# A change to a kernel

A Trainium2 kernel in Tile. Each change is traced through the code before it is run; then its result is given, and at the end why.

## The inputs

From the reference program:

~~~python
D_MODEL = 1024
BATCH = 1
SEQ = 128
DEPTH = 1
DEC_BATCH = 1
DEC_SEQ = 1024
PAST_LEN = 128
GRID_W = 64
D_RNN = 1024
N_LRU_HEADS = 4
LRU_HEAD_DIM = D_RNN // N_LRU_HEADS
LRU_C = 8.0
CONV_W = 4
CONV_LEFT = 2
CONV_RIGHT = 1
D_FNET = 512
N_FNET_GROUPS = 8
FNET_GROUP_DIM = D_FNET // N_FNET_GROUPS
N_IN = 2 * D_RNN + D_FNET + 2 * D_MODEL
D_FF = ((8 * D_MODEL + 3 * 256 - 1) // (3 * 256)) * 256
EPS = 1e-6
kernel_name = "hybrid_rglru_fnet_diffusion_step"
_drawn_inputs = setup_inputs
def setup_inputs(seed: int = 0) -> dict:
    key = jax.random.key(seed)
    ks = jax.random.split(key, 26)
    f32 = jnp.float32
    nrm = lambda k, s, sc: jax.random.normal(k, s, f32) * sc
    u = jax.random.uniform(ks[15], (DEPTH, 2, D_RNN), f32, minval=0.9, maxval=0.999)
    a0 = u ** (1.0 / LRU_C)
    lru_lambda = jnp.log(a0) - jnp.log1p(-a0)
    return {
        "x_prompt": nrm(ks[0], (BATCH, SEQ, D_MODEL), 1.0),
        "x_sample": nrm(ks[1], (DEC_BATCH, DEC_SEQ, D_MODEL), 1.0),
        "state_lru": nrm(ks[2], (DEC_BATCH, DEPTH, 2, D_RNN), 0.5),
        "c": nrm(ks[3], (DEC_BATCH, D_MODEL), 1.0),
        "c_ctx": nrm(ks[4], (D_MODEL,), 1.0),
        "norm1_g": 1.0 + nrm(ks[5], (DEPTH, D_MODEL), 0.02),
        "norm2_g": 1.0 + nrm(ks[6], (DEPTH, D_MODEL), 0.02),
        "ada_w": nrm(ks[7], (DEPTH, D_MODEL, 6 * D_MODEL), 0.02),
        "ada_b": nrm(ks[8], (DEPTH, 6 * D_MODEL), 0.02),
        "w_in": nrm(ks[9], (DEPTH, D_MODEL, N_IN), D_MODEL ** -0.5),
        "b_in": nrm(ks[10], (DEPTH, N_IN), 0.02),
        "conv_w": nrm(ks[11], (DEPTH, CONV_W, D_RNN), CONV_W ** -0.5),
        "conv_b": nrm(ks[12], (DEPTH, D_RNN), 0.02),
        "lru_wa": nrm(ks[13], (DEPTH, 2, N_LRU_HEADS, LRU_HEAD_DIM, LRU_HEAD_DIM), LRU_HEAD_DIM ** -0.5),
        "lru_ba": nrm(ks[14], (DEPTH, 2, D_RNN), 0.02),
        "lru_wx": nrm(ks[16], (DEPTH, 2, N_LRU_HEADS, LRU_HEAD_DIM, LRU_HEAD_DIM), LRU_HEAD_DIM ** -0.5),
        "lru_bx": nrm(ks[17], (DEPTH, 2, D_RNN), 0.02),
        "lru_lambda": lru_lambda,
        "w_lru_out": nrm(ks[18], (DEPTH, D_RNN, D_MODEL), D_RNN ** -0.5),
        "w_fnet_out": nrm(ks[19], (DEPTH, D_FNET, D_MODEL), D_FNET ** -0.5),
        "w_out": nrm(ks[20], (DEPTH, D_MODEL, D_MODEL), D_MODEL ** -0.5),
        "ffn_w_in": nrm(ks[21], (DEPTH, D_MODEL, 2 * D_FF), D_MODEL ** -0.5),
        "ffn_w_out": nrm(ks[22], (DEPTH, D_FF, D_MODEL), D_FF ** -0.5),
        "final_g": 1.0 + nrm(ks[23], (D_MODEL,), 0.02),
    }
def setup_inputs(seed=0):
    import zlib
    import numpy as np
    out = dict(_drawn_inputs(seed))
    spreads = {}
    factors = {'norm1_g': 4.608, 'norm2_g': 7.801, 'lru_ba': 8.0, 'lru_bx': 7.469, 'final_g': 2.907}
    for name, (base, spread) in spreads.items():
        noise = np.random.default_rng([zlib.crc32(name.encode()), seed]).standard_normal(out[name].shape)
        drawn = base * np.exp(spread * noise) if base else spread * noise
        out[name] = __import__('jax').numpy.asarray(drawn.astype(out[name].dtype))
    for name, factor in factors.items():
        out[name] = (out[name] * factor).astype(out[name].dtype)
    return out
~~~

## The kernel

This version passes the check below. Parts that the changes do not touch are left out, as marked.

~~~python
import math
import sys
from contextlib import ExitStack
import numpy as np
import concourse.bass as bass
import concourse.tile as tile
from concourse import mybir
from concourse._compat import with_exitstack
F32 = mybir.dt.float32
F32R = mybir.dt.float32r
AF = mybir.ActivationFunctionType
ALU = mybir.AluOpType
PSUM = bass.MemoryType.PSUM
DRAM = bass.MemoryType.DRAM
P = 128
D = 1024
KD = D // P
LAT = 1024
CTX = 128
T = LAT + CTX
CH = T // 3
H = T // 2
HC = H // 2
NPRE = 6
# ... lines 25 to 34 left out
_VECS = [("n1g", 8), ("n2g", 8), ("fg", 8), ("b_in", 36), ("cw", 32), ("cb", 8), ("ba", 16), ("bx", 16),
         ("lam", 16), ("st", 16), ("ada_b", 48), ("c", 16)]
# ... lines 37 to 42 left out
class Step:
    def __init__(self, t, pe, post=None, pieces=(), pre=None, before=None, quiet=False):
        self.t, self.pe, self.post, self.pieces, self.pre, self.before = t, pe, post, list(pieces), pre, before
        self.quiet, self.after = quiet, None
        self.cap = 3 - max(1, len(self.pieces))
@with_exitstack
def kernel_body(ctx: ExitStack, tc: tile.TileContext, xT, vecs, cbc, bfb, ada1, ada2, w_in, w_xf, gatew,
                         w_lru, w_fnet, w_fnq, w_out, w_uv, w_ff, w_ff2, dftc, dftx, identd, y_out, st_out):
    nc = tc.nc
    nc_v, nc_a, nc_p, nc_t, nc_s = nc.vector, nc.scalar, nc.gpsimd, nc.tensor, nc.sync
    cst = ctx.enter_context(tc.tile_pool(name="cst", bufs=1))
    lp = ctx.enter_context(tc.tile_pool(name="lp", bufs=4))
    tp = ctx.enter_context(tc.tile_pool(name="tp", bufs=NT))
    sm = ctx.enter_context(tc.tile_pool(name="sm", bufs=2))
    psa = ctx.enter_context(tc.tile_pool(name="psa", bufs=2, space=PSUM))
    dr = ctx.enter_context(tc.tile_pool(name="dr", bufs=1, space=DRAM))
    pools, open_pools = {}, {}
    def open_pool(key, *defs, **kw):
        for g in reversed(open_pools.pop(key, [])):
            g.__exit__(None, None, None)
        gs = [tc.tile_pool(name=n, bufs=b, reuse_waits="tile", **kw) for n, b in defs]
        for (n, _), g in zip(defs, gs):
            pools[n.rstrip("0123456789")] = g.__enter__()
        open_pools[key] = gs
    def close_pools():
        for key in list(open_pools):
            open_pool(key)
    scope = {"w": 0}
    def scope_w(n):
        scope["w"] = n
        open_pool("w", *([("wraw%d" % n, 4), ("who%d" % n, 5)] if n == 1 else [("wraw%d" % n, 3), ("whl%d" % n, 3)]))
    ctx.enter_context(tc.manual_schedule())
    scope_w(0)
    open_pool("z", ("psz0", 2), space=PSUM)
    held = []
    def live():
        held[:] = [t for t in held if sys.getrefcount(t) > 3]
        return len(held)
    def TT(name, dt=F32, shape=(P, T)):
        t = tp.tile(list(shape), dt, name=name, tag="T")
        held.append(t)
        return t
    def LL(name, shape=(P, T)):
        return lp.tile(list(shape), F32, name=name, tag="L")
    def Z(name="z"):
        return pools["psz"].tile([P, 3, 512], F32, name=name, tag="z")
    def G(name="g"):
        return pools["psg"].tile([P, 2, 512], F32, name=name, tag="g")
    def A(name="a"):
        return psa.tile([P, 512], F32, name=name, tag="a")
    gelu_d = dr.tile([KD, P, T], F32, name="gelu_d")
# ... lines 94 to 100 stand in the diff
    nc_s.dma_start(vec[:], vecs)
    ident = cst.tile([P, P], F32, name="ident")
    nc_s.dma_start(ident[:], identd)
    adaw = {}
    def ada_load(q):
        adaw[q] = []
        for k in range(0, KD, 2):
            t = TT(f"ada{q}_{k}", shape=(P, 2, 512))
            nc_s.dma_start(t[:], ada1[q, k // 2])
            adaw[q].append(t)
    x = []
    def x_load(*ks):
        for k in ks:
            t = TT(f"x{k}")
            nc_s.dma_start(t[:], xT[k])
            x.append(t)
    ada_load(0)
    def V(name, i=0, n=1):
        return vec[:, VOFF[name] + i:VOFF[name] + i + n]
    ones = cst.tile([P, P], F32, name="ones")
    nc_v.memset(ones, 1.0)
    omean = cst.tile([P, 2], F32, name="omean")
    nc_v.memset(omean, 1.0 / D)
    epst = cst.tile([P, 1], F32, name="epst")
    nc_v.memset(epst, EPS)
    stt = cst.tile([P, 16], F32, name="stt")
    s1 = cst.tile([P, 2, 8], F32, name="s1")
    b1 = cst.tile([P, 2, 8], F32, name="b1")
    mods = cst.tile([P, 4, 2, 8], F32, name="mods")
# ... lines 130 to 142 left out
    state = {"dma": 0, "prep": 0}
    raws, hls = {}, {}
    class Item:
        def __init__(self, dma, prep, scope):
            self.dma, self.prep, self.scope = dma, prep, scope
# ... lines 148 to 158 left out
    def piece_prep(i):
        if isinstance(pieces[i], Item):
            hls[i] = pieces[i].prep()
            return
        r = raws.pop(i)
        h = pools["whl"].tile([P, 2, 1024], F32R, name="hl", tag="hl")
        nc_a.copy(h[:, 0], r)
# ... lines 166 to 169 left out
    def advance(dma_to, prep_to):
        end = next((i for i in range(state["prep"], len(pieces)) if scopes[i] != scope["w"]), len(pieces))
        prep_to = min(prep_to, end)
        dma_to = min(dma_to, end)
        while state["prep"] < prep_to:
            if state["dma"] <= state["prep"]:
                piece_dma(state["dma"])
                state["dma"] += 1
            piece_prep(state["prep"])
            state["prep"] += 1
        while state["dma"] < dma_to:
            piece_dma(state["dma"])
            state["dma"] += 1
    woven = []
    def weave():
        for f in woven.pop(0) if woven else ():
            f()
    def mm3(ps, hl, wk, ks, xhi, xlo, first, last):
        for k in ks:
            weave()
# ... lines 190 to 192 left out
            for i, (w, xx) in enumerate(passes):
# ... lines 194 to 196 left out
    def split(src, hi, lo, eng=None):
        (eng or nc_v.tensor_copy)(hi, src)
        nc_v.tensor_sub(lo, src, hi.bitcast(F32))
# ... lines 200 to 205 left out
    def stat_mean(acc, *spans):
        st = A("st")
        for t, (a, _, _, _) in enumerate(q for s in spans for q in token_tiles(*s)):
            nc_t.matmul(st[:, 2 * t:2 * t + 2], acc[:, a:a + P], omean[:], start=True, stop=True)
        return st
    def stat_rsqrt(st, n):
        r = sm.tile([P, 18], F32, name="r", tag="r")
        nc_a.activation(r[:, :2 * n], st[:, :2 * n], AF.Sqrt, bias=epst[:])
# ... lines 214 to 218 left out
    def stat_bcast(rr, dst, skip=None):
        for t, o in enumerate(dst):
# ... lines 221 to 226 left out
    def softplus():
        sp = LL("sp", (P, 144))
# ... lines 229 to 232 left out
        nc_v.tensor_tensor(na, nl, lam, op=ALU.min)
# ... lines 234 to 236 left out
        nc_v.tensor_scalar(e2, ey, 2.0, None, op0=ALU.add)
# ... lines 238 to 250 left out
        nc_v.tensor_scalar(pm, nl, 0.0, None, op0=ALU.max)
        nc_v.scalar_tensor_tensor(spp, ser, 2.0, pm, op0=ALU.mult, op1=ALU.add)
        nc_v.tensor_scalar(spn, spp, -8.0, None, op0=ALU.mult)
        nc_v.tensor_scalar(spp, spp, 8.0, None, op0=ALU.mult)
    hhi, hlo = [None] * KD, [None] * KD
    def ada_split(q):
        hl = []
        for j in range(4):
# ... lines 259 to 261 left out
            nc_a.copy(hi, raw)
# ... lines 263 to 273 left out
    def to_row(ps, n):
        row = LL("row", (P, 512))
        nc_a.copy(row[:4, :n], ps[:4, :n])
# ... lines 277 to 296 left out
    def make_xs(k):
        xshi[k] = TT(f"xshi{k}", F32R)
        xslo[k] = TT(f"xslo{k}", F32R)
        for v, sl in enumerate((slice(0, LAT), slice(LAT, T))):
            nc_a.mul(xshi[k][:, sl], x[k][:, sl], s1[:, v, k:k + 1])
        for v, sl in enumerate((slice(0, LAT), slice(LAT, T))):
            nc_v.scalar_tensor_tensor(xslo[k][:, sl], x[k][:, sl], s1[:, v, k:k + 1], xshi[k][:, sl].bitcast(F32),
                                      op0=ALU.mult, op1=ALU.subtract)
    def make_h(k):
        nc_a.activation(x[k][:, :LAT], x[k][:, :LAT], AF.Identity, bias=b1[:, 0, k:k + 1], scale=s1[:, 0, k:k + 1])
        nc_a.activation(x[k][:, LAT:], x[k][:, LAT:], AF.Identity, bias=b1[:, 1, k:k + 1], scale=s1[:, 1, k:k + 1])
        hhi[k] = TT(f"hhi{k}", F32R)
        hlo[k] = TT(f"hlo{k}", F32R)
        split(x[k], hhi[k], hlo[k], nc_a.copy)
    bg = []
    def drain(n=0):
        while len(bg) > n:
            bg.pop(0)[0]()
    def zpost_sigmoid_spill(dst, bi):
        def post(ps, m):
            s = TT("sg")
            nc_a.activation(v3(s[:]), ps[:, :, :CH], AF.Sigmoid, bias=V("b_in", bi + m))
            nc_p.dma_start(dst[m], s[:])
            cost["A"] += 1.3
        return post
    def zstep(piece, post, m, hi=None, lo=None, free=False):
        box = {}
        def pe(hl):
# ... lines 325 to 327 left out
            if free:
                (hi or hhi).clear()
                (lo or hlo).clear()
        return Step(11.75, pe, lambda: post(box["ps"], m), [piece])
    def yr_post(ps, m):
        s = TT("gel")
        nc_a.activation(v3(s[:]), ps[:, :, :CH], AF.Gelu_apprx_tanh, bias=V("b_in", 8 + m))
        nc_p.dma_start(gelu_d[m], s[:])
# ... lines 336 to 346 left out
    def ada_tasks():
        def load(n):
            t = LL("adar", (P, 1024))
# ... lines 350 to 362 left out
        def fin():
# ... lines 364 to 369 left out
            env.clear()
        return [(start, 4.8, 0)] + [((lambda n=n: dot(n)), 0, 2.6) for n in range(32)] + [(fin, 0, 1.0)]
    xc, xchi, xclo = {}, {}, {}
    def xr_post(ps, b):
        xp = LL("xp", (P, 1158))
        for o in (0, 1026, 1156):
            nc_p.memset(xp[:, o:o + 2], 0.0)
# ... lines 377 to 380 left out
        ac = LL("ac", (P, 1158))
        cw = [V("cw", 8 * k + b) for k in range(4)]
        nc_a.activation(ac[:, :1154], xp[:, :1154], AF.Identity, bias=V("cb", b), scale=cw[0])
# ... lines 384 to 392 left out
        split(t, xchi[b], xclo[b])
        cost["A"] += 3.2
        cost["D"] += 6.3
    def gate_steps(b):
        box = {}
        steps = []
        hd = b // 2
        for g in range(4):
# ... lines 401 to 407 left out
            def post(g=g):
                t = TT(f"g{b}_{g}")
# ... lines 410 to 414 left out
                if g == 3:
                    bg.extend(lru_tasks(b, box))
# ... lines 417 to 419 left out
            steps.append(Step(2.95, pe, post, [gatew[b // 2, b % 2]] if g == 0 else [], quiet=g < 3))
        return steps
    def lru_tasks(b, box):
# ... lines 423 to 426 left out
        def f_load():
            e["gel"] = LL("gelr")
            nc_s.dma_start(e["gel"][:], gelu_d[b])
        def f_exp(d):
            a[d] = TT(f"a{b}{d}")
            nc_a.activation(a[d], r[d], AF.Exp, scale=spn[:, 8 * d + b:8 * d + b + 1])
        def f_tanh(d):
            nc_a.activation(r[d], r[d], AF.Tanh, scale=spp[:, 8 * d + b:8 * d + b + 1])
        def f_ix(d):
            nc_v.tensor_mul(gi[d], gi[d], xc[b])
        def f_sq(d):
            sq[d] = TT(f"sq{b}{d}")
            (nc_p, nc_v)[d].tensor_mul(sq[d], a[d], a[d])
# ... lines 440 to 443 left out
        def f_scan(d):
            nc_v.tensor_mul(r[d], r[d], gi[d])
            h0 = V("st", 8 * d + b)
            if d == 0:
                nc_v.tensor_tensor_scan(sq[d][:, :LAT], a[d][:, :LAT], r[d][:, :LAT], h0, op0=ALU.mult, op1=ALU.add)
                nc_v.tensor_tensor_scan(sq[d][:, LAT:], a[d][:, LAT:], r[d][:, LAT:], 0.0, op0=ALU.mult, op1=ALU.add)
                nc_v.tensor_copy(stt[:, b:b + 1], sq[d][:, T - 1:T])
            else:
# ... lines 452 to 455 left out
                nc_v.tensor_tensor_scan(rv(sq[d], LAT, T), rv(a[d], LAT, T), rv(r[d], LAT, T), 0.0,
# ... lines 457 to 460 left out
        def f_p():
            nc_v.tensor_mul(sq[0], sq[0], e["gel"])
            nc_p.dma_start(p_d[b], sq[0][:])
            del xc[b]
            for q in (a, sq, r, gi):
                q.clear()
            box.clear()
            e.clear()
        seq = [(f_load, 0, 0)]
        for f, ca, cd in ((f_exp, 1.35, 0), (f_tanh, 1.35, 0), (f_ix, 0, 1.35), (f_sq, 0, 0.7), (f_m2, 0, 1.35),
                          (f_sqrt, 1.3, 0), (f_scan, 0, 3.1)):
            for d in range(2):
                seq.append(((lambda f=f, d=d: f(d)), ca, cd))
        seq.append((f_rec, 0, 1.35))
        seq.append((f_p, 0, 1.35))
        return seq
# ... lines 477 to 480 left out
    def xf_before():
        drain()
# ... lines 483 to 489 left out
    def xf_step(hf):
        box = {}
        def pe(hl):
            zs = [Z(), Z()]
            box["zs"] = zs
            for t in range(9):
                weave()
# ... lines 497 to 517 left out
        def post():
            out((6, 8))
            box.clear()
        return Step(23.5, pe, post, [w_xf[hf, 0], w_xf[hf, 1]], before=xf_before if hf == 0 else None)
    def dft_a(ct):
        c0 = (ct % 2) * P
        def part(q):
# ... lines 525 to 534 left out
            for c in range(2):
                o = uv[:, c, 4 * q:4 * q + 4, :].rearrange("p (e r) w -> p e r w", e=2)
                (nc_v.tensor_copy if c else nc_a.copy)(o, pv[:, c])
# ... lines 538 to 548 left out
    def dft_b(ct):
        def part(q):
# ... lines 551 to 565 left out
            nc_a.copy(dst[:m, :, 0:2, o * 64:o * 64 + 64], pv[:m, :n, :, 0:64])
# ... lines 567 to 574 left out
    def dft_c(pair, odd):
        def grid_part():
            f = F[pair, odd] = LL("F", (P, 2, NF))
# ... lines 578 to 586 left out
            for h in range(2):
                (nc_v.tensor_copy if h else nc_a.copy)(
# ... lines 589 to 592 left out
        def rest_part():
            f = F.pop((pair, odd))
# ... lines 595 to 601 left out
            if odd:
                seq = [(dx[:, 136 + 62 * (1 - t):264 + 62 * (1 - t)], uc[:, 2 * pair + t, C2:]) for t in range(2)]
                seq += [(dx[:, 326 + 2 * (1 - t):454 + 2 * (1 - t)], uc[:, 2 * pair + t, :C2]) for t in range(2)]
            else:
                seq = [(dc[:, 388 + 64 * (1 - t):516 + 64 * (1 - t)], uc[:, 2 * pair + t, :C2]) for t in range(2)]
            for i, (w, xx) in enumerate(seq):
                nc_t.matmul(o, w, xx, start=(i == 0), stop=(i == len(seq) - 1))
# ... lines 609 to 618 left out
            split(f, fhi[i], flo[i], nc_a.copy)
            if odd:
                for q in range(2):
                    del fx["va", pair, q]
                if pair == 1:
                    fx.clear()
                    x_, r = nyq["x"], nyq.pop("f")
                    nc_a.copy(x_[:72], r[:72])
# ... lines 627 to 630 left out
    def nyq_before():
        nyq["x"] = TT("nqx", F32R, (P, 2, NF))
        nyq["f"] = TT("nqf", F32, (P, 2, NF))
        nc_p.memset(nyq["f"][:72], 0.0)
        r = nyq["r"] = LL("nqr", (P, 1024))
        nc_p.memset(r[:72], 0.0)
        for o in (0, 32, 64):
            nc_s.dma_start(r[o:o + 8], w_fnq)
    def nyq_weights():
        r = nyq.pop("r")
        w = nyq["w"] = TT("nqw", F32R, (P, 1024))
        nc_a.copy(w[:72], r[:72])
# ... lines 643 to 645 left out
    lbox = {}
    def load_l(key, src, new=None):
        t = (new or LL)("ld")
        nc_s.dma_start(t[:], src)
        lbox[key] = t
    ob_op = {}
    def ob_item(m):
# ... lines 653 to 656 left out
        def prep():
            if m % 2 == 0:
                ob_op[m // 2] = pools["whl"].tile([P, 2, 1024], F32R, name="hl", tag="hl")
            h, r = ob_op[m // 2], box.pop("r")
            s = LL("fe", (P, 512))
# ... lines 662 to 664 left out
            nc_a.copy(h[:, 0, o], s)
# ... lines 666 to 669 left out
        return Item(dma, prep, 0)
    def ob_steps(m):
        box = {}
        def part(odd, hl):
            w = ob_op[m // 2]
            ps = box["ps"]
            for k in range(2):
                for i, (we, x_) in enumerate(((0, fhi), (0, flo), (1, fhi))):
# ... lines 678 to 688 left out
        def post_e():
            box["e"] = TT("eb", shape=(P, 2, NF))
            nc_a.copy(box["e"], box["ps"][:, :2, :NF])
            cost["A"] += 0.8
        def pe_o(hl):
            part(1, hl)
            if m % 2 == 1:
                del ob_op[m // 2]
            if m == KD - 1:
                fhi.clear()
                flo.clear()
                nyq.clear()
        def post_o():
            g = TT("gbob")
            sb = lbox.pop(("sgb", m))
            ps, eb = box["ps"], box["e"]
            n = LAT + C2
            rows = ps[:, :2, :8 * NW].rearrange("p h (r w) -> p h r w", w=NW)
            er = eb[:, :, :8 * NW].rearrange("p h (r w) -> p h r w", w=NW)
            nc_a.copy(g[:, :LAT].rearrange("p (h r w) -> p h r w", h=2, w=64)[:, :, :, 0:NW], rows)
            nc_a.copy(g[:, LAT:n].rearrange("p (h n) -> p h n", h=2), ps[:, :2, 8 * NW:NF])
            g3 = g[:, :LAT].rearrange("p (r w) -> p r w", w=64)
            for h, r0, r1, to in ((0, 1, 8, slice(15, 8, -1)), (1, 0, 8, slice(8, 0, -1)), (0, 0, 1, slice(0, 1))):
                nc_v.scalar_tensor_tensor(g3[:, to, 63:32:-1], er[:, h, r0:r1, 1:32], 2.0, rows[:, h, r0:r1, 1:32],
                                          op0=ALU.mult, op1=ALU.subtract)
            gx = g[:, LAT:]
            for h, a, b in ((0, 1, NC), (1, NC, CTX - C2 + 1)):
                o = 8 * NW - h * NC
# ... lines 717 to 723 stand in the diff
        return (Step(1.95, pe_e, post_e, [ob_item(m), ob_item(m + 1)] if m % 2 == 0 else []),
                Step(1.65, pe_o, post_o))
    def sgb_load(*ms):
        for m in ms:
            load_l(("sgb", m), sgb_d[m], TT)
    phi, plo = [None] * KD, [None] * KD
    def p_tasks():
        def f(k):
            t = TT("pl")
            nc_s.dma_start(t[:], p_d[k])
            lbox["p", k] = t
        def g(k):
            if k + 2 < KD:
                f(k + 2)
            phi[k] = TT(f"phi{k}", F32R)
            plo[k] = TT(f"plo{k}", F32R)
            split(lbox.pop(("p", k)), phi[k], plo[k], nc_a.copy)
        return [((lambda: (f(0), f(1))), 0, 0)] + [((lambda k=k: g(k)), 1.2, 1.4) for k in range(KD)]
    mx = [[None] * KD, [None] * KD]
    def oa_post(ps, m):
        s = lbox.pop(("sga", m))
        q = lbox.pop(("gbob", m))
        nc_v.tensor_mul(v3(s[:]), ps[:, :, :CH], v3(s[:]))
        nc_v.tensor_add(s, s, q)
        for h in range(2):
            sc = s[:, h * H:(h + 1) * H]
            t = mx[h][m] = TT("mx", F32R, (P, 2, H))
            nc_a.copy(t[:, 0], sc)
            nc_v.tensor_sub(t[:, 1], sc, t[:, 0].bitcast(F32))
        cost["D"] += 4.2
        cost["A"] += 1.4
    x2 = [None] * KD
    acc2 = {}
    def resid(dst, ps, gq, m, src, lo, hi):
        e = min(hi, LAT)
        nc_v.scalar_tensor_tensor(dst[:, lo:e], ps[:, :e - lo], mods[:, gq, 0, m:m + 1], src[:, lo:e],
                                  op0=ALU.mult, op1=ALU.add)
        if e < hi:
            nc_v.scalar_tensor_tensor(dst[:, e:hi], ps[:, e - lo:hi - lo], mods[:, gq, 1, m:m + 1], src[:, e:hi],
                                      op0=ALU.mult, op1=ALU.add)
    def resid2(dst, ps, gq, m, src):
        nc_v.scalar_tensor_tensor(dst[:, :768].rearrange("p (c n) -> p c n", c=2), ps[:, 0:2, :CH],
                                  mods[:, gq, 0, m:m + 1], src[:, :768].rearrange("p (c n) -> p c n", c=2),
                                  op0=ALU.mult, op1=ALU.add)
    def accum_sq(m, lo, hi, add, new=None):
        if lo not in acc2:
            if "a" not in acc2:
                acc2["a"] = LL("acc2")
            acc2[lo] = True
            nc_a.activation(acc2["a"][:, lo:hi], x2[m][:, lo:hi], AF.Square)
        else:
            s = (new or LL)("sq2", shape=(P, hi - lo))
            nc_a.activation(s, x2[m][:, lo:hi], AF.Square)
# ... lines 777 to 782 stand in the diff
                    nc_t.matmul(ps[:, c, :HC], w(e, k), xx[:, c * HC:(c + 1) * HC],
                                start=(first and i == 0 and j == 0), stop=(last and i == len(ks) - 1 and j == 2), skip_group_check=not first)
    def two(ap):
        return ap.rearrange("p (c n) -> p c n", c=2)
    def wo_step(m, half):
        box = {}
        lo = half * H
        def pe(hl):
            if half == 0:
                w = hl[0]
                if m >= 5:
                    lbox["wo", m] = w
            else:
                w = lbox.pop(("wo", m)) if m >= 5 else hl[0]
            ps = box["ps"] = G()
            mm_half(ps, lambda e, k: w[:, e, k * P:(k + 1) * P], range(KD), lambda k: (mx[half][k][:, 0], mx[half][k][:, 1]))
            if m == (4 if half else KD - 1):
# ... lines 800 to 805 stand in the diff
            if half == 0:
                x2[m] = TT(f"x2_{m}")
                nc_v.scalar_tensor_tensor(two(x2[m][:, :H]), ps[:, :, :HC], mods[:, 0, 0, m:m + 1], two(src[:, :H]),
                                          op0=ALU.mult, op1=ALU.add)
            else:
                e = LAT - H - HC
                for v, c, a, n in ((0, 0, 0, HC), (0, 1, 0, e), (1, 1, e, HC - e)):
                    o = c * HC + a
                    nc_v.scalar_tensor_tensor(x2[m][:, H + o:H + o + n], ps[:, c, a:a + n], mods[:, 0, v, m:m + 1],
                                              src[:, o:o + n], op0=ALU.mult, op1=ALU.add)
            nc_p.dma_start(x2_d[m][:, lo:lo + H], x2[m][:, lo:lo + H])
            accum_sq(m, lo, lo + H, nc_v.tensor_add)
            cost["D"] += 1.7
            cost["A"] += 0.8
        def pre():
            t = LL("ld", (P, H))
            nc_s.dma_start(t[:], xT[m][:, lo:lo + H])
            lbox["x", m, half] = t
        return Step(6.4, pe, post, [] if half and m >= 5 else [w_out[m]], pre=pre)
    bop, b22, thi, tlo = [None] * KD, [None] * 4, [None] * KD, [None] * KD
    nb = {}
# ... lines 827 to 832 stand in the diff
            z = G("bc")
            flat = z[:].rearrange("p c n -> p (c n)")
            nb["bc"] = [flat]
        else:
            nb["bc"] = [A("bc")[:], A("bc")[:]]
        dst, skip = [], []
        for s, o in zip(spans2[half], nb["bc"]):
            for _, c, a, n in token_tiles(*s):
                dst.append(o[:, a - s[0]:a - s[0] + n])
                skip.append(c)
        stat_bcast(nb["rr"], dst, skip)
    def norm2_scale(k, half):
        for v, (s, bc) in enumerate(zip(spans2[half], nb["bc"])):
            o = x2[k][:, s[0]:s[1]]
            nc_v.scalar_tensor_tensor(o, o, s2[:, v, k:k + 1], bc[:, :s[1] - s[0]], op0=ALU.mult, op1=ALU.mult)
    def norm2_shift(k, half):
        for v, s in enumerate(spans2[half]):
            o = x2[k][:, s[0]:s[1]]
# ... lines 851 to 888 stand in the diff
                return bop[k][:, 0], bop[k][:, 1]
            if name == "B21":
                return bop[k + 4][:, 0], bop[k + 4][:, 1]
            if name == "B22":
                return b22[k][:, 0], b22[k][:, 1]
            q, c = {"T1": (k, 0), "T3": (k, 1), "T4": (k + 4, 0), "T2": (k + 4, 1)}[name]
            return thi[q][:, c], tlo[q][:, c]
        return f
    shi, slo = {}, {}
    fbox = {}
    class Unit:
        pass
    unit_of = {}
    def unit_items(j, rest):
        un = unit_of[j]
        ho = lambda: pools["who"].tile([P, 2, 512], F32R, name="ho", tag="ho")
        def load(both):
            un.a1 = raw_tile()
            nc_s.dma_start(un.a1[:], w_uv[j])
            if both:
                un.a2 = raw_tile()
                nc_s.dma_start(un.a2[:], w_uv[NJ + j])
        def parts(src):
            h = ho()
            nc_a.copy(h[:, 0], src)
            nc_v.tensor_sub(h[:, 1], src, h[:, 0].bitcast(F32))
            cost["A"] += 0.6
            cost["D"] += 0.7
            return h
        def s2_():
            un.x = LL("sx", (P, 1024))
            nc_v.tensor_add(un.x[:, 0:512], un.a2[:, 0:512], un.a2[:, 512:])
            nc_v.tensor_sub(un.x[:, 512:], un.a1[:, 0:512], un.a2[:, 0:512])
            nc_v.tensor_sub(un.a2[:, 0:512], un.x[:, 0:512], un.a1[:, 0:512])
            cost["D"] += 2.1
            return parts(un.a2[:, 0:512])
        def s4_():
            nc_v.tensor_sub(un.a1[:, 512:], un.a1[:, 512:], un.a2[:, 0:512])
# ... lines 927 to 939 left out
            return head + a12
        s2 = [Item((lambda: load(True)) if rest else no, s2_, 1)]
        tail = [Item(no, lambda: parts(un.x[:, 512:]), 1), Item(no, lambda: parts(un.x[:, 0:512]), 1),
                Item(no, lambda: parts(un.a2[:, 512:]), 1), Item(no, s4_, 1)]
        return s2 + tail if rest else head + s2 + a12 + tail
    def unit_steps(j, rest=None, W=None):
        un = unit_of.setdefault(j, Unit())
        items = unit_items(j, rest)
        sps = {}
        def product(name, grp, x, first):
            def pe(hl):
                if first:
                    setattr(un, grp, G())
                w = hl[0]
                mm_half(getattr(un, grp), lambda e, k: w[:, e, k * P:(k + 1) * P], range(4), x_of(x), first)
            return pe
        def ps(grp):
            return getattr(un, grp)[:, :, :HC]
        def e1():
            un.w1 = W()
            nc_a.copy(two(un.w1[:, 0:H]), ps("al"))
            cost["A"] += 0.7
        def e2():
            nc_a.activation(two(un.w1[:, H:T]), ps("al"), AF.Silu)
            un.al = None
            cost["A"] += 0.8
        def e6():
            nc_v.tensor_add(two(un.w1[:, 0:H]), ps("be"), two(un.w1[:, 0:H]))
# ... lines 968 to 974 stand in the diff
            nc_v.tensor_add(two(un.w2[:, H:T]), ps("de"), two(un.w2[:, 0:H]))
            cost["D"] += 0.75
        def e4():
            nc_v.tensor_add(two(un.w2[:, 0:H]), ps("ga"), two(un.w1[:, 0:H]))
            un.ga = None
            nc_v.tensor_mul(un.w1[:, H:T], un.w1[:, H:T], un.w2[:, 0:H])
            nc_p.dma_start(s_d[j][:, 0:H], un.w1[:, H:T])
            cost["D"] += 1.5
        def e3():
            nc_v.tensor_add(two(un.w1[:, 0:H]), ps("de"), two(un.w1[:, 0:H]))
            un.de = None
            nc_a.activation(un.w1[:, 0:H], un.w1[:, 0:H], AF.Silu)
            nc_v.tensor_mul(un.w2[:, H:T], un.w2[:, H:T], un.w1[:, 0:H])
            nc_p.dma_start(s_d[j][:, H:T], un.w2[:, H:T])
            un.w1 = un.w2 = None
            cost["D"] += 1.5
            cost["A"] += 0.8
        todo = {"P1": ("al", "B11", True, e1), "P6": ("be", "T2", True, e6), "P2": ("al", "B21", False, e2),
                "P7": ("ga", "T3", True, e7), "P5": ("de", "T1", True, e5), "P4": ("ga", "T4", False, e4),
                "P3": ("de", "B22", False, e3)}
        order = ["P1", "P2"] if rest is None else ["P6", "P7", "P5", "P4", "P3"] if rest else list(todo)
        for n, item in zip(order, items):
            grp, x, first, post = todo[n]
            st = Step(3.2, product(n, grp, x, first), post, [item])
            st.cap = 3
            sps[n] = st
        return sps
    def s_load(j):
        t = LL("sld")
        nc_s.dma_start(t[:], s_d[j])
        fbox["u", j] = t
    def s_split(j):
        shi[j] = TT("shi", F32R)
        slo[j] = TT("slo", F32R)
        split(fbox.pop(("u", j)), shi[j], slo[j], nc_a.copy)
        cost["D"] += 1.3
        cost["A"] += 1.3
    def fo_step(gi, m):
# ... lines 1013 to 1022 left out
        def post():
            resid2(x2[m], box["ps"], 3, m, x2[m])
            resid(x2[m], box["ps"][:, 2, :], 3, m, x2[m], 768, T)
# ... lines 1026 to 1034 left out
        def pre():
            if gi == 0:
                x2[m] = TT(f"x2_{m}")
                nc_s.dma_start(x2[m][:], x2_d[m])
        return Step(1.47 * n, pe, post, [w_ff[gi - 1, m // 2] if n == 4 else w_ff2[m // 4]] if m % per == 0 else [],
                    pre=pre)
    SPANS = ((640, T), (0, CH), (CH, 640))
    def last_step(si, ms):
# ... lines 1043 to 1045 left out
        def pe(hl):
            if hl:
# ... lines 1048 to 1051 left out
                split(r, wh, wl, nc_a.copy)
# ... lines 1053 to 1055 left out
            order = [(j, b, m) for j in js for b, m in enumerate(ms)]
            if si > 0:
                order = [(j, b, m) for b, m in enumerate(ms) for j in js]
            for j, b, m in order:
                if si == 2 and ms[0] == 3 and j == js[0] and m == ms[1]:
                    nb["rr"] = stat_sum(acc2["a"], *SPANS[1])
# ... lines 1062 to 1064 left out
                for i, (ww, xx) in enumerate(((whi, shi[j]), (whi, slo[j]), (wlo, shi[j]))):
                    nc_t.matmul(ps[:, b, :hi - lo], ww, xx[:, lo:hi], start=(j == js[0] and i == 0),
                                stop=(j == js[-1] and i == 2))
        def post():
            for b, m in enumerate(ms):
                resid(x2[m], box["ps"][:, b, :], 3, m, x2[m], lo, hi)
            for m in ms:
                accum_sq(m, lo, hi, nc_v.tensor_add if (si == 2 and m > 5) or (si == 1 and m > 5) else nc_p.tensor_add, TT)
# ... lines 1073 to 1078 left out
    def final_out(si, groups=((0,), (1,), (2,), (3,), (4,), (5,), (6,), (7,)), bc=None):
        lo, hi = SPANS[si]
        bc = nb["bc"] if bc is None else bc
        for ks in groups:
            t = TT("yt", shape=(P, len(ks), hi - lo))
            for i, k in enumerate(ks):
                nc_v.scalar_tensor_tensor(t[:, i], x2[k][:, lo:hi], V("fg", k), bc[:, :hi - lo], op0=ALU.mult,
                                          op1=ALU.mult)
            nc_s.dma_start(y_out[ks[0]:ks[-1] + 1, :, lo:hi].rearrange("k p n -> p k n"), t[:])
    steps = []
    for m in range(KD):
        steps.append(zstep(w_in[8 + m], yr_post, m))
    gbp = zpost_sigmoid_spill(sgb_d, 28)
    gap = zpost_sigmoid_spill(sga_d, 20)
    gs = [zstep(w_in[28 + m], gbp, m) for m in range(KD)] + [zstep(w_in[20 + m], gap, m, free=m == KD - 1) for m in range(KD)]
    def g():
        return gs.pop(0)
    steps += [g() for _ in range(4)]
    for hd in range(4):
        steps.append(zstep(w_in[2 * hd], xr_post, 2 * hd))
        steps.append(zstep(w_in[2 * hd + 1], xr_post, 2 * hd + 1))
        steps.append(g())
        steps.extend(gate_steps(2 * hd))
        steps.append(g())
        steps.extend(gate_steps(2 * hd + 1))
# ... lines 1104 to 1106 left out
    dc = [[dft_c(pair, odd) for odd in range(2)] for pair in range(2)]
    one = lambda fs: [[f] for f in fs]
    steps += [xf0, xf1]
    xf1.before = lambda: woven.extend(one(da[0] + da[1][:4]))
    tail = gs[:]
    gs.clear()
    tail[0].before = lambda: nyq_before() or woven.extend([[da[1][4], db[0][0]]] + one(db[0][1:] + db[1] + da[2][:2]))
    tail[1].before = lambda: woven.extend(one(da[2][2:4]) + [[da[2][4], da[3][0]]] + one(da[3][1:4])
                                                         + [[da[3][4], dc[0][0][0]], [dc[0][0][1], nyq_weights]])
    tail[2].before = lambda: woven.extend(one(dc[0][1] + db[2] + db[3]))
    tail[3].before = lambda: woven.extend(one(dc[1][0] + dc[1][1]))
    steps += tail
    ob = [ob_steps(m) for m in range(KD)]
    ob[0][0].before = lambda: (open_pool("z", ("psg0", 3), space=PSUM), drain())
    pt = [f for f, _, _ in p_tasks()]
    ob[5][0].after = pt[0]
    tail[3].cap = 4
    ob[0][0].pre = lambda: sgb_load(0, 1, 2)
    for m in range(KD):
        ob[m][0].cap = 4 if m < 2 else 2
        if 0 < m < 6:
            ob[m][0].pre = lambda m=m: sgb_load(m + 2)
        if m > 4:
            ob[m][1].after = pt[m - 4]
    steps.append(ob[0][0])
    for m in range(1, KD):
        steps += [ob[m][0], ob[m - 1][1]]
    steps.append(ob[-1][1])
# ... lines 1135 to 1141 stand in the diff
    wo1 = [wo_step(m, 0) for m in range(KD)]
    wo1[0].before = lambda: open_pool("z", ("psg1", 3), space=PSUM)
    wo1[6].cap, wo1[7].cap = 1, 0
    steps += wo1
    wo2 = [wo_step(m, 1) for m in (7, 6, 5, 0, 1, 2, 3, 4)]
    wo2[0].cap, wo2[1].cap = 0, 1
    wo2[1].before = lambda: norm2_sum(0)
# ... lines 1149 to 1178 stand in the diff
                p2(hl)
                bop[:] = [None] * KD
                for q in GRPS[0]:
                    s_load(q)
                    s_split(q)
            def last_p3(hl):
                p3(hl)
                b22[:] = [None] * 4
                hl.clear()
                hls.clear()
                scope_w(2)
                advance(state["prep"] + 2, state["prep"] + 1)
            def last_p4(hl):
                p4(hl)
                thi[:] = [None] * KD
                tlo[:] = [None] * KD
            us["P2"].pe, us["P3"].pe, us["P4"].pe = last_p2, last_p3, last_p4
        steps += us.values()
    for gi, js in enumerate(GRPS):
        if gi + 1 < len(GRPS):
            for m in range(KD):
                steps.append(fo_step(gi, m))
            if gi == 0:
                steps[-KD].before = lambda: open_pool("z", ("psz2", 2), space=PSUM)
            continue
        for si in range(3):
            ss = [last_step(si, ms) for ms in ((0, 1, 2), (3, 4, 5), (6, 7))]
            if si == 0:
                ss[0].before = acc2.clear
            elif si == 1:
                ss[1].before = lambda: nb.update(rr=stat_sum(acc2["a"], *SPANS[0]))
                q1 = ss[1].pe
                ss[1].pe = lambda hl, p1=q1: (p1(hl), final_bcast(0))
                ss[2].before = lambda: final_out(0)
            else:
                q1 = ss[1].pe
                ss[1].pe = lambda hl, p1=q1: (p1(hl), final_bcast(1))
                ss[2].before = lambda: final_out(1, [(0, 1), (2, 3)])
            steps += ss
    ends = []
    for s in steps:
        pieces.extend(s.pieces)
        ends.append(len(pieces))
    past = False
    for q in pieces:
        past = past or isinstance(q, Item) and q.scope == 1
        scopes.append(q.scope if isinstance(q, Item) else 2 if past else 0)
    advance(2, 0)
# ... lines 1227 to 1231 left out
    def square(k):
        if k == 0:
            accs["a"] = LL("acc")
            nc_a.activation(accs["a"], x[0], AF.Square)
        else:
            sq = LL("sq")
            nc_a.activation(sq, x[k], AF.Square)
            (nc_p if k < 6 else nc_v).tensor_add(accs["a"], accs["a"], sq)
    def bias_row(q0):
        ps = A("bw")
        for q in (q0, q0 + 1):
            n = 0
            for k in range(KD):
                for i in range(2):
                    nc_t.matmul(ps[:4, (q - q0) * P:(q - q0 + 1) * P], b4[:, k, :], hls[q][:, i, k * P:(k + 1) * P],
# ... lines 1247 to 1249 left out
    def bias_cols(q0, row):
        tr = to_cols(row, 256)
        for q in (q0, q0 + 1):
            nc_v.tensor_scalar(bz[:, q, :], tr[:, 2 * (q - q0):2 * (q - q0) + 2], V("b_in", 8 + q), None, op0=ALU.add)
    def block_out(q, t):
        for v, sl in enumerate((slice(0, LAT), slice(LAT, T))):
            nc_a.activation(t[:, sl], t[:, sl], AF.Gelu_apprx_tanh, bias=bz[:, q, v:v + 1])
        nc_p.dma_start(gelu_d[q], t[:])
# ... lines 1258 to 1265 left out
    advance(2, 2)
# ... lines 1267 to 1284 left out
    advance(4, 3)
    st = stat_mean(accs["a"], (0, T))
    zc = []
    for q in range(2):
        zc.append(TT("zc"))
        nc_a.copy(v3(zc[q][:]), zz[q][:, :, :CH])
    rr = stat_rsqrt(st, 9)
# ... lines 1292 to 1297 left out
    for c in range(3):
        a = A("bc")
        stat_bcast(rr[:, 6 * c:6 * c + 6], [a[:, t * P:(t + 1) * P] for t in range(3)])
        nc_a.copy(bct[:, c * CH:(c + 1) * CH], a[:, :CH])
# ... lines 1302 to 1311 left out
    advance(5, 4)
    for k in range(KD):
# ... lines 1314 to 1318 left out
        if k == 3:
# ... lines 1320 to 1324 left out
            advance(7, 6)
# ... lines 1326 to 1333 left out
    zc.clear()
    zz.clear()
    accs.clear()
    del hls[3], bct, rr, st, row
    bg.append((softplus, 0, 5.0))
    bg.extend(ada_tasks())
    tP = 0.0
    cost["A"] = cost["D"] = 10.0
    for i in range(4, len(steps)):
        s = steps[i]
        if i + 1 < len(steps) and steps[i + 1].pre is not None and not getattr(steps[i + 1], "pd", False):
            steps[i + 1].pd = True
            steps[i + 1].pre()
        prep_to = ends[i] + s.cap
        advance(prep_to + (5 if scope["w"] == 1 else 2), prep_to)
        if s.before is not None:
            s.before()
        hl = [hls[q] for q in range(ends[i] - len(s.pieces), ends[i])]
# ... lines 1352 to 1359 left out
        while bg and ((not s.quiet and max(cost["A"], cost["D"]) < tP - MARGIN) or live() > NT - 4):
            f, ca, cd = bg.pop(0)
            f()
            cost["A"] += ca
            cost["D"] += cd
# ... lines 1365 to 1370 left out
        steps[i] = None
    nc_p.dma_start(st_out, stt[:])
    bc = nb["bc"]
    st = stat_mean(acc2["a"], SPANS[2])
    final_out(1, [(4, 5)], bc)
    nb["rr"] = stat_rsqrt(st, 2)
# ... lines 1377 to 1396 left out
    return dftc.astype(np.float32), dftx.astype(np.float32), np.eye(P, dtype=np.float32)
# ... lines 1398 to 1400 left out
def _cols(v):
    v = np.asarray(v).reshape(-1, P)
    return v.T
def kernel(**inputs):
# ... lines 1405 to 1410 left out
    xT = xs.T.reshape(KD, P, T)
# ... lines 1412 to 1416 left out
        c2.reshape(2, KD, P).transpose(2, 1, 0).reshape(P, 16)], axis=1)
    aw = g["ada_w"][0]
    ada1 = aw[:, :2048].reshape(4, 2, P, 2, 4, 256).transpose(4, 0, 2, 1, 3, 5).reshape(4, 4, P, 2, 512)
    ada2 = aw.T.reshape(6, 8, P, D)
# ... lines 1421 to 1449 left out
    for i, shape in enumerate([(KD, P, T), (P, 16)]):
# ... lines 1451 to 1454 left out
    yT = r.results[0]["out_0_dram"].reshape(D, T)
    y = np.ascontiguousarray(yT.T)
    st = r.results[0]["out_1_dram"].reshape(P, 2, KD).transpose(1, 2, 0).reshape(1, 1, 2, D)
    return (y[LAT:].reshape(1, CTX, D), y[:LAT].reshape(1, LAT, D), np.ascontiguousarray(st))
~~~

## The check

Each version is built for the chip and then run in the instruction-level simulator with its race detector on. The run must end, and the outputs must be finite and agree with the reference within bounds. A version can fail by a data race, a semaphore race, a deadlock, NaN or inf, wrong values, a read of memory that it has not written, or a refusal by the build. The simulator fills memory that was never written with NaN and refuses most reads of bytes that still belong to an earlier tile. Tile gives a tile its slot at its first write; tiles of one tag take their slots in the order in which the code first writes them, while other ready work may be reordered; a deadlock over slots is found when the kernel is built.

## Change 1, to the kernel above

~~~diff
--- before.py
+++ after.py
@@ -94,7 +94,6 @@
     p_d = dr.tile([KD, P, T], F32, name="p_d")
     sga_d = dr.tile([KD, P, T], F32, name="sga_d")
     sgb_d = dr.tile([KD, P, T], F32, name="sgb_d")
-    gbob_d = dr.tile([KD, P, T], F32, name="gbob_d")
     x2_d = dr.tile([KD, P, T], F32, name="x2_d")
     s_d = dr.tile([NJ, P, T], F32, name="s_d")
     vec = cst.tile([P, NV], F32, name="vec")
@@ -717,7 +716,7 @@
                 nc_v.scalar_tensor_tensor(gx[:, CTX - a:CTX - b:-1], eb[:, h, o + a:o + b], 2.0, ps[:, h, o + a:o + b],
                                           op0=ALU.mult, op1=ALU.subtract)
             nc_v.tensor_mul(g, g, sb)
-            nc_p.dma_start(gbob_d[m], g[:])
+            lbox["gbob", m] = g
             cost["A"] += 0.9
             cost["D"] += 2.7
             box.clear()
@@ -777,6 +776,7 @@
             add(acc2["a"][:, lo:hi], acc2["a"][:, lo:hi], s)
     def mm_half(ps, w, ks, xs, first=True, last=True):
         for i, k in enumerate(ks):
+            weave()
             xhi, xlo = xs(k)
             for j, (e, xx) in enumerate(((0, xhi), (0, xlo), (1, xhi))):
                 for c in range(2):
@@ -800,6 +800,7 @@
                 mx[half][:] = [None] * KD
                 if half:
                     scope_w(1)
+                    advance(state["prep"] + 6, state["prep"] + 3)
         def post():
             src = lbox.pop(("x", m, half))
             ps = box["ps"]
@@ -827,6 +828,8 @@
     spans2 = (((0, H),), ((H, LAT), (LAT, T)))
     def norm2_sum(half):
         st = stat_mean(acc2["a"], *spans2[half])
+        if half:
+            acc2.clear()
         nb["rr"] = stat_rsqrt(st, 5)
     def norm2_bcast(half):
         if half == 0:
@@ -851,38 +854,47 @@
             nc_a.activation(o, o, AF.Identity, bias=mods[:, 1, v, k:k + 1])
     def norm2_tasks0():
         def f(k):
-            norm2_scale(k, 0)
+            if k == 0:
+                norm2_scale(0, 0)
             t = bop[k] = TT("b1", F32R, (P, 2, H))
             o = x2[k][:, :H]
             nc_a.activation(t[:, 0], o, AF.Identity, bias=mods[:, 1, 0, k:k + 1])
+            if k + 1 < KD:
+                norm2_scale(k + 1, 0)
             nc_v.scalar_tensor_tensor(t[:, 1], o, mods[:, 1, 0, k:k + 1], t[:, 0].bitcast(F32), op0=ALU.add,
                                       op1=ALU.subtract)
             norm2_shift(k, 0)
-        return [((lambda k=k: f(k)), 1.6, 1.6) for k in (1, 5, 2, 6, 3, 7, 0, 4)]
+        return [((lambda k=k: f(k)), 1.6, 1.6) for k in range(KD)]
     def norm2_tasks1():
-        def f(q):
+        def scale(q):
             for k in (q, q + 4):
                 norm2_scale(k, 1)
                 norm2_shift(k, 1)
-            b12, b2 = x2[q][:, H:], x2[q + 4][:, H:]
             t = b22[q] = TT("b22", F32R, (P, 2, H))
-            nc_a.copy(t[:, 0], b2)
+            nc_a.copy(t[:, 0], x2[q + 4][:, H:])
+        def t2(q):
+            b12, b2, t = x2[q][:, H:], x2[q + 4][:, H:], b22[q]
             nc_v.tensor_sub(x2[q][:, :H], b12, x2[q][:, :H])
             nc_v.tensor_sub(b12, b2, b12)
             nc_v.tensor_sub(t[:, 1], b2, t[:, 0].bitcast(F32))
-        def g(q):
-            b2 = x2[q + 4][:, H:]
             nc_v.tensor_sub(b2, b2, x2[q][:, :H])
-            nc_v.tensor_sub(x2[q + 4][:, :H], x2[q + 4][:, :H], b2)
-            for k in (q, q + 4):
-                thi[k] = TT("thi", F32R, (P, 2, H))
-                tlo[k] = TT("tlo", F32R, (P, 2, H))
-                split(two(x2[k][:]), thi[k], tlo[k][:], nc_a.copy)
-                x2[k] = None
-        out = []
-        for q in (1, 2, 3, 0):
-            out += [((lambda q=q: f(q)), 2.7, 4.1), ((lambda q=q: g(q)), 2.3, 4.3)]
-        return out
+            thi[q + 4], tlo[q + 4] = [TT(n, F32R, (P, 2, H)) for n in ("thi", "tlo")]
+            nc_a.copy(thi[q + 4][:, 1], b2)
+        def t2_lo(q):
+            nc_v.tensor_sub(tlo[q + 4][:, 1], x2[q + 4][:, H:], thi[q + 4][:, 1].bitcast(F32))
+        def t13(q):
+            thi[q], tlo[q] = [TT(n, F32R, (P, 2, H)) for n in ("thi", "tlo")]
+            split(two(x2[q][:]), thi[q], tlo[q][:], nc_a.copy)
+            x2[q] = None
+        def t4(q):
+            o = x2[q + 4][:, :H]
+            nc_v.tensor_sub(o, o, x2[q + 4][:, H:])
+            split(o, thi[q + 4][:, 0], tlo[q + 4][:, 0], nc_a.copy)
+            x2[q + 4] = None
+        seq = [(scale, 0), (scale, 1), (t2, 0), (scale, 2), (t2_lo, 0), (t2, 1), (scale, 3), (t2_lo, 1), (t2, 2),
+               (t2_lo, 2), (t2, 3), (t2_lo, 3)] + [(t13, q) for q in range(4)] + [(t4, q) for q in range(4)]
+        us = {scale: 1.8, t2: 3.0, t2_lo: 0.75, t13: 1.35, t4: 1.5}
+        return [((lambda f=f, q=q: f(q)), 0.0, us[f]) for f, q in seq]
     def x_of(name):
         def f(k):
             if name == "B11":
@@ -968,7 +980,7 @@
             un.be = None
             cost["D"] += 0.75
         def e7():
-            un.w2 = LL("w2")
+            un.w2 = TT("w2") if j < 3 else LL("w2")
             nc_v.tensor_add(two(un.w2[:, 0:H]), ps("ga"), two(un.w1[:, 0:H]))
             cost["D"] += 0.75
         def e5():
@@ -1135,7 +1147,7 @@
     oa = []
     for m in range(KD):
         s = zstep(w_lru[m], oa_post, m, phi, plo, m == KD - 1)
-        s.pre = lambda m=m: (load_l(("sga", m), sga_d[m]), load_l(("gbob", m), gbob_d[m]))
+        s.pre = lambda m=m: load_l(("sga", m), sga_d[m])
         oa.append(s)
     oa[0].before = lambda: ([f() for f in pt[4:]], open_pool("z", ("psz1", 2), space=PSUM))
     steps += oa
@@ -1149,30 +1161,37 @@
     p1 = wo2[1].pe
     wo2[1].pe = lambda hl: (p1(hl), norm2_bcast(0))
     wo2[2].before = lambda: (bg.extend(norm2_tasks0()), drain(7))
-    for q, n in ((3, 5), (4, 4), (5, 3), (6, 2), (7, 0)):
+    for q, n in ((3, 5), (4, 3), (5, 1), (6, 0)):
         wo2[q].before = lambda n=n: drain(n)
     for q in wo2:
         q.quiet = True
     steps += wo2
-    pu = [unit_steps(j, None, (lambda: TT("w1")) if j > 1 else (lambda: LL("w1"))) for j in range(NPRE)]
+    spent = [0.0]
+    def quota(us):
+        while bg and spent[0] < us:
+            f, _, cd = bg.pop(0)
+            f()
+            spent[0] += cd
+    pu = [unit_steps(j, None, (lambda: TT("w1")) if j > 2 else (lambda: LL("w1"))) for j in range(NPRE)]
     order = [(0, 1), (1, 1), (0, 2), (1, 2), (2, 1), (3, 1), (2, 2), (4, 1), (3, 2), (5, 1), (4, 2), (5, 2)]
     pre_items = {}
     for i, (j, n) in enumerate(order):
         st = pu[j][f"P{n}"]
         st.quiet = True
         if i == 0:
-            q0 = st.pe
-            st.pe = lambda hl, p=q0: (p(hl), norm2_sum(1))
+            st.before = lambda: woven.extend([[], [], [], [lambda: norm2_sum(1)]])
         elif i == 1:
-            q0 = st.pe
-            st.pe = lambda hl, p=q0: (p(hl), norm2_bcast(1))
+            st.before = lambda: woven.extend([[], [], [lambda: norm2_bcast(1)], []])
             st.after = lambda: bg.extend(norm2_tasks1())
-        elif i < 10:
-            st.before = lambda n=9 - i: drain(n)
+        else:
+            st.before = lambda i=i: quota(2.5 * (i - 1))
         steps.append(st)
-    steps[-1].before = drain
     for j in range(NJ):
         us = unit_steps(j, j < NPRE, lambda: TT("w1"))
+        if j == 0:
+            for n, name in enumerate(("P6", "P7", "P5", "P4")):
+                us[name].quiet = True
+                us[name].before = lambda n=n: quota((27.5, 31.0, 34.0, 99.0)[n])
         if j == NJ - 1:
             p2, p3, p4 = us["P2"].pe, us["P3"].pe, us["P4"].pe
             def last_p2(hl):
~~~

### Trace

1. Hunks in order.
 - `gbob_d` is dropped. `lbox["gbob", m] = g` keeps eight tag-T tiles until `oa_post`, and the `oa` pre-load loses its gbob part.
 - `mm_half` calls `weave()` once per k.
 - After `scope_w(1)` comes `advance(state["prep"] + 6, state["prep"] + 3)`.
 - `norm2_sum(1)` clears `acc2`.
 - `norm2_tasks0` runs k = 0..7 and scales one k ahead. `norm2_tasks1` is cut into scale, t2, t2_lo, t13 and t4.
 - `w2` is tag T for j < 3. `w1` of j = 2 moves from T to L.
 - The `wo2` drains change, the norm2 sum and broadcast become woven, and `quota` paces bg.

2. gbob: does another name still read DRAM? `oa_post` pops `("gbob", m)`, and `post_o` stores that same key after `nc_v.tensor_mul(g, g, sb)`. All ob steps precede oa in `steps`. `box.clear()` does not drop g, since `lbox` holds it. The operand `q` is SBUF F32 of width T in `nc_v.tensor_add(s, s, q)`, which is legal.

3. T slots in oa: phi and plo hold 16, gbob 8-m, mx 2m. For m=0 the post needs 16+8+2=26; for m=3, 16+5+6+2=29; for m=6, 16+2+12+2=32. At m=7 the last matmul has already finished with phi and plo. The passing code also reaches 32: at the end of the old norm2 work, bop 8, b22 4, thi and tlo 16, w1 4. So 32 slots exist.

4. Weave: could old entries be left over? The eight oa steps call `mm3` with `weave()` for every k and add nothing, so `woven` has long been emptied. For P1 of unit 0, four entries meet `range(4)`: `norm2_sum(1)` runs at k=3. For P1 of unit 1, `norm2_bcast(1)` runs at k=2 and the last empty entry is popped at k=3. Nothing spills over.

5. Does `norm2_sum(1)` come before the last `accum_sq`? Formerly it ran at the end of the same `pe`, and posts lie outside `pe`, so the post of `wo2[7]` was already emitted. Its matmuls inside the open `al` group go to an `A` tile. The Trainium skill's PSUM page limits what `first_mm` clears to the bank that holds the output, and two live PSUM tiles do not share one, so the group in G keeps its bits. Closed.

6. `acc2.clear()`: the next users are `last_step` posts, which find "a" missing and allocate anew. `ss[0].before = acc2.clear` then clears an empty dict. The `stat_mean` is issued before the clear, and `st` is what the rsqrt reads.

7. tasks0: `wo2[2].before` does `drain(7)`, so task 0 runs scale(0), bop[0], scale(1), shift(0). A middle trip, k=4, scales 5 and shifts 4. k=7 does not scale further. Each k is scaled exactly once and before use. `drain(0)` comes at `wo2[6]`, before P1 reads bop and before `nb["bc"]` is replaced. The G broadcast holds one of three slots until its last scale, which leaves two for the wo2 products.

8. tasks1 arithmetic, q=0. Old f: A=b12-A, b12=b2-b12, t1=b2-t0; old g: b2=b2-A, then o=o-b2. New t2 performs the first four in that order, and t4 the fifth. T2 is thi[q+4][:,1], copied from b2 after its update; t2_lo reads the same b2. T4 is thi[q+4][:,0], from t4. T1 and T3 are both halves of x2[q], split in t13. Same values. b22's copy in scale precedes t2's overwrite, and the dependency tracking orders the two engines.

9. Quota: running sums are scale 1.8 and 3.6, t2(0) 6.6, scale(2) 8.4, t2_lo(0) 9.15, ..., t2_lo(3) 22.2, t13 23.55, 24.9, 26.25, 27.6, t4 29.1 to 33.6. i=2 asks 2.5 and runs two tasks. i=11 asks 25 and ends at t13(2). P6 (27.5) runs t13(3) and reads T2, done. P7 (31) reads T3, done. P5 (34) finishes t4(3) and reads T1. P4 reads T4, done. No product meets a missing operand. If the `live()` guard pops tasks, they only run earlier.

10. T slots here. Before t13: bop 8, x2 8, b22 4, the t2 tiles 8, w1 of j=3,4,5 3, which makes 31. Each t13 takes two before x2[q] is free: 33, 34, 35, 36, ending at 35. Then t4 frees one each. Is NT at least 36? If not, ACT would wait at t13 for a slot that only the later t4 frees, and the build would find a deadlock. The line that sets NT is left out.

11. In bytes: T is 1152·4=4608; 36 of them are 165,888. The w pools take 36,864 and lp about 18,560, together 221,312 before constants. The Trainium skill's SBUF page gives 229,376 active and about 212,992 after the descriptor scratch. With the full scratch reserved NT would be about 32 or 33; how the build object is set up is in left-out lines of `kernel`. The move of j=2's w1 to L lowers this peak from 37 to 36, as if fitted to 36. The question stays open.

12. L slots, four: w1 of units 0, 1 and 2, plus `sx` of unit 0. acc2's last reader is in step 0. w2 of j < 3 is in T, so a fifth L tile is not needed; unit 0's e3 frees w1 before later units add more. At e7 of unit 0, T holds 28+3+1+1=33, below step 10's peak.

13. The new `advance` in `scope_w(1)`: it stops at `end`, prepares three items into five `who` slots and starts DMA three items past them, less than the ordinary 5 past. `whl` readers, the wo2 matmuls, are issued before the pool closes.

14. PSUM A slots: `st` is released by the rsqrt activation, then two bc tiles use both slots until scale(3). No other `A` is requested in that interval, and rr depends only on work issued earlier, so PE is not held by a later instruction.

15. Weighing: values, keys, weave counts and operand readiness all close. The riskiest access is t13's first write to a T slot at a peak of 36, which rests on the unseen NT; failing there would be a deadlock at the build. For the data itself the riskiest is P4's read of T4, closed by `us[name].before = lambda n=n: quota((27.5, 31.0, 34.0, 99.0)[n])`. No printed line shows NT under 36, so the forecast is a pass with real doubt, deadlock being the alternative.

Verdict before the run: it passes the check (chance of passing: 62 in 100).

### Result

The version deadlocked.

~~~text
DeadlockException: Deadlock detected!
Tile wr_8026 (needed by I-8027, InstDMACopy from kernel.py::919) is waiting for a slot of tag 'wr' (without tag= or offset=, a tile's tag is its name) of pool 'wraw1' (bufs=4); all of that tag's slots are held by wr_7645, wr_7647, wr_7835, wr_7837.
Tile tlo_7882 (needed by I-7884, InstTensorTensor from kernel.py::198) is waiting for a slot of tag 'T' of pool 'tp' (bufs=33); all of that tag's slots are held by b1_7049, b1_7117, b1_7122, b1_7188, b1_7193, b1_7259, b1_7264, b1_7327, b22_7570, b22_7580, b22_7657, b22_7735, thi_7614, thi_7694, thi_7770, thi_7844, thi_7873, thi_7877, thi_7881, tlo_7615, tlo_7695, tlo_7771, tlo_7845, tlo_7874, tlo_7878, w1_7722, w1_7798, x2_2_6590, x2_3_6652, x2_4_6714, x2_5_6776, x2_6_6833, x2_7_6890.
If the tiles on a line above must be live at the same time, raise bufs= for their tag or give some of them another tag.
  line 1471, in kernel: with _tile.TileContext(nc) as tc:
~~~

## Trying a fix

Step 10 found it, with NT now printed as bufs=33: tlo_7882, t13(2)'s second tile, waits behind 8 b1, 4 b22, 7 thi, 6 tlo, 2 w1 and 6 x2. Only the later t4 frees x2_4 to x2_7. The wr_8026 line is likely a consequence.

~~~diff
--- before.py
+++ after.py
@@ -893,5 +893,5 @@
             x2[q + 4] = None
         seq = [(scale, 0), (scale, 1), (t2, 0), (scale, 2), (t2_lo, 0), (t2, 1), (scale, 3), (t2_lo, 1), (t2, 2),
-               (t2_lo, 2), (t2, 3), (t2_lo, 3)] + [(t13, q) for q in range(4)] + [(t4, q) for q in range(4)]
+               (t2_lo, 2), (t2, 3), (t2_lo, 3)] + [(f, q) for q in range(4) for f in (t13, t4)]
         us = {scale: 1.8, t2: 3.0, t2_lo: 0.75, t13: 1.35, t4: 1.5}
         return [((lambda f=f, q=q: f(q)), 0.0, us[f]) for f, q in seq]
~~~

Each t13 takes two slots and frees x2[q]; the t4 behind it frees x2[q + 4]. From 30 or 31 tiles every pair peaks at 32 or 33 and returns to its start. Under quota alone the sum is 30.75 before t13(3), so P7's 31.0 still runs it; P5's 34.0 runs t4(3). Unit 0's w2 makes 32. The wraw1 wait or a later L or PSUM wait could prove a separate fault. Chance of passing: 82 in 100.

The patched version passed the check.

The run confirms the new order: with each `t4` behind its `t13`, 33 slots suffice. It is a cure, for the check; the patched version was not run on a chip. No run tested the `wr` line apart, but it went with the same patch. The 32 given for unit 0's `w2` takes x2[7] as already freed, as when the `live()` guard has run `t4(3)`; under quota alone x2[7] is still held there and the count is 33, which also fits. What is given up is order: under quota alone T3 is complete only at 32.1, after three `t4`, instead of 27.6. Another place is `t2`, which allocates T4's halves long before `t4` writes them.

## Why change 1 failed

The rule: a tile waits for a slot of its tag until an earlier tile of that tag is released, and under `tc.manual_schedule()` a queued instruction that writes such a tile cannot step behind the release it needs. Before the change, `g(q)` allocated and filled the pair's `thi` and `tlo` one k at a time and let each x2[k] go before the next two tiles, so the sources left as the results came. In the patched version each `t13` and `t4` pair ends with as many T tiles as it began.

On a chip. The build stops while the instructions are being ordered, so no program exists and nothing reaches a chip.

The trace in hindsight. Step 10 counted the growth and named the right failure, but step 11 let it go: "as if fitted to 36", a purpose read into the w1 move without a check. Its own bytes spoke against that. Lp and the w pools take about 55,424, and the SBUF page's usable space of about 208 KiB leaves about 157,400, room for 34 tiles of 4608 before any constant. A peak of 36 fits only if the descriptor scratch is ignored. Step 15 then weighed the unseen NT as if nothing bounded it.

Step 9 called the `live() > NT - 4` guard harmless. With 33 slots it fires above 29, so it likely fired at 30 and pulled t13(0) to t13(2) together, before unit 5's w1 was written; the close ids 7873, 7877 and 7881 fit. Step 10's base of 31 was thus 30 here, which moves the block from t13(1) to t13(2) and leaves the deadlock. The instruction that waits is the `tensor_sub` on DVE that writes `tlo`, not one on ACT as step 10 expected, and it stands ahead of the release of its own x2[2] as well as of every `t4`. The patched version needs no more than 33 from either base.

To carry over. When a reordering allocates tiles early and delays the release of their sources, take the peak tile count per tag and bound the unseen `bufs` by the usable bytes per partition on the SBUF page, rather than by what the change seems to intend.
